# A change to a kernel

A Trainium2 kernel in raw Bass. Each change is traced through the code before it is run; then its result is given, and at the end why.

## The inputs

From the reference program:

~~~python
D_MODEL = 1024
BATCH = 1
SEQ = 1024
DEPTH = 1
DEC_BATCH = 8
DEC_SEQ = 8
PAST_LEN = 2048
PAGE_SIZE = 128
HEAD_DIM = 64
A_WIDTH = D_MODEL // 2
N_HEADS_A = A_WIDTH // HEAD_DIM
IDX_HEADS = 4
IDX_DIM = 64
IDX_SCALE = (IDX_HEADS * IDX_DIM) ** -0.5
ATT_SCALE = HEAD_DIM ** -0.5
TOPK_MAX = 256
Q_BLOCK = 128
REL_BUCKETS = 32
REL_MAX_DIST = 128
HEAD_B = 64
B_WIDTH = D_MODEL // 2
N_HEADS_B = B_WIDTH // HEAD_B
D_DECAY = 64
D_AAA = 64
D_GATE = 128
GN_EPS = 64e-5
D_FF = 4 * D_MODEL
RMS_EPS = 1e-6
RWKV_SPLIT = (B_WIDTH, D_DECAY, B_WIDTH, B_WIDTH, D_AAA, D_GATE)
RWKV_COLS = 3 * B_WIDTH + D_DECAY + D_AAA + D_GATE
RWKV_OFF = 3 * A_WIDTH + IDX_HEADS * IDX_DIM + IDX_DIM + IDX_HEADS
SPLIT_SIZES = (A_WIDTH, A_WIDTH, A_WIDTH, IDX_HEADS * IDX_DIM, IDX_DIM, IDX_HEADS, RWKV_COLS, D_MODEL, D_MODEL)
N_COLS = RWKV_OFF + RWKV_COLS + 2 * D_MODEL
kernel_name = 'hybrid_dsa_rwkv7_gated_step'
~~~

The reference program's inputs, by name, type and shape:

~~~text
x_prompt: float32 [1, 1024, 1024]
x_sample: float32 [8, 8, 1024]
cache_k: float32 [160, 128, 8, 64]
cache_v: float32 [160, 128, 8, 64]
cache_idx_k: float32 [160, 128, 64]
state_wkv: float32 [8, 8, 64, 64]
state_shift: float32 [8, 1024]
page_table: int32 [8, 16]
rel_bias: float32 [32, 8]
norm_mix: float32 [1024]
w_in: float32 [1024, 5700]
rwkv_mu: float32 [1792]
rwkv_w0: float32 [512]
rwkv_w2: float32 [64, 512]
rwkv_a0: float32 [512]
rwkv_a2: float32 [64, 512]
rwkv_g2: float32 [128, 512]
rwkv_k_k: float32 [512]
rwkv_k_a: float32 [512]
rwkv_r_k: float32 [8, 64]
rwkv_ln_w: float32 [512]
rwkv_ln_b: float32 [512]
w_branch_a: float32 [512, 1024]
w_branch_b: float32 [512, 1024]
w_out: float32 [1024, 1024]
norm_mlp: float32 [1024]
w_mlp_in: float32 [1024, 4096]
w_mlp_out: float32 [4096, 1024]
norm_final: float32 [1024]
~~~

## The kernel

This version passes the check below. Parts that the changes do not touch are left out, as marked.

~~~python
import itertools
from contextlib import ExitStack
import concourse.bass as bass
import numpy as np
from concourse import mybir
F32 = mybir.dt.float32
BF16 = mybir.dt.bfloat16
I32 = mybir.dt.int32
ALU = mybir.AluOpType
ACT = mybir.ActivationFunctionType
AX = mybir.AxisListType
ds = bass.ds
D = 1024
KO = D // 128
TP = 1024
NB, ST = 8, 8
TS = NB * ST
NT = TP + TS
NTX = NT + NB
PAST, PAGE = 2048, 128
NPG = PAST // PAGE
HA, DH = 8, 64
HP = HA // 2
# ... lines 24 to 26 left out
NEG = -1.0e30
W_Q, W_K, W_V, W_QI, W_KI, W_WI = 0, 512, 1024, 1536, 1792, 1856
W_RW = 1860
W_R, W_WD, W_RK, W_RV, W_AD, W_GD = (W_RW + o for o in (0, 512, 576, 1088, 1600, 1664))
W_GA, W_GB = 3652, 4676
B_QI, B_KI, B_R, B_RK, B_RV, B_LO, B_GD, B_Q, B_K, B_V, NBLK = 0, 2, 3, 7, 11, 15, 16, 17, 21, 25, 29
CH = [(0, 384), (384, 384), (768, 320)]
CHX = [(0, 384), (384, 384), (768, 328)]
class Prog:
    def __init__(self, nc, stack):
        self.nc, self.stack = nc, stack
# ... lines 38 to 43 left out
    def sb(self, name, shape, dt=F32, stack=None):
        return (stack or self.stack).enter_context(self.nc.sbuf_tensor(self._name(name), shape, dt))
    def ps(self, name, shape, stack):
        return stack.enter_context(self.nc.psum_tensor(self._name(name), shape, F32))
    def sem(self, name):
        self.sems.append(self.counts.enter_context(self.nc.semaphore(self._name(name))))
        return self.sems[-1]
    def stage(self, program, *args, **kw):
        self.sems = []
        with ExitStack() as self.counts:
            program(self.nc, self, *args, **kw)
            with self.nc.Block() as block:
                @block.sync
                def _(sp):
                    for s in self.sems:
                        sp.sem_clear(s)
    def dram(self, name, shape, dt=F32):
        return self.nc.dram_tensor(name, shape, dt, kind="Internal").ap()
class Chain:
    def __init__(self, eng, sem):
        self.eng, self.sem, self.n, self.seen = eng, sem, 0, 0
    def mark(self, ins):
        self.n += 1
        ins.then_inc(self.sem, 1)
    def wait(self):
        if self.seen < self.n:
            self.eng.wait_ge(self.sem, self.n)
            self.seen = self.n
    def done(self, ins):
        self.mark(ins)
        self.wait()
    def restart(self):
        assert self.seen == self.n, "wait before the loop, and at the end of its body"
        self.eng.sem_clear(self.sem)
        self.n = self.seen = 0
def constants(nc, p):
    p.ident = p.sb("ident", [128, 128])
    p.ones = p.sb("ones", [128, 128])
    p.halves = p.sb("halves", [128, 128])
    p.settled = {n: p.stack.enter_context(nc.semaphore("settled_" + n)) for n in ("sp", "pe", "dve")}
    s = p.sem("const_made")
    with nc.Block() as block:
        @block.gpsimd
        def _(pool):
            nc.gpsimd.memset(p.ident[:, :], 0.0).then_inc(s, 1)
            nc.gpsimd.memset(p.halves[:, :], 0.0).then_inc(s, 1)
            nc.gpsimd.memset(p.ones[:, :], 1.0).then_inc(s, 1)
            pool.wait_ge(s, 3)
            nc.gpsimd.affine_select(out=p.ident[:, :], in_=p.ident[:, :], compare_op=ALU.not_equal, fill=1.0,
                                    base=0, pattern=[[-1, 128]], channel_multiplier=1).then_inc(s, 1)
            pool.wait_ge(s, 4)
            nc.gpsimd.memset(p.halves[0:64, 0:64], 1.0).then_inc(s, 1)
            pool.wait_ge(s, 5)
            nc.gpsimd.memset(p.halves[64:128, 64:128], 1.0).then_inc(s, 1)
# ... lines 98 to 223 stand in the diff
    s = p.sem("neg_made")
    with nc.Block() as block:
        @block.gpsimd
        def _(pool):
            nc.gpsimd.memset(p.neg_p[:, :], 0.0).then_inc(s, 1)
            nc.gpsimd.memset(p.neg_s[:, :], 0.0).then_inc(s, 1)
            pool.wait_ge(s, 2)
            nc.gpsimd.affine_select(out=p.neg_p[:, :], in_=p.neg_p[:, :], compare_op=ALU.is_ge, fill=NEG, base=0,
                                    pattern=[[-1, 128]], channel_multiplier=1).then_inc(s, 1)
            v = p.neg_s[:, :].rearrange("p (b j) -> p b j", b=NB)
            nc.gpsimd.affine_select(out=v, in_=v, compare_op=ALU.is_ge, fill=NEG, base=0,
                                    pattern=[[-ST, NB], [-1, ST]], channel_multiplier=1).then_inc(s, 1)
            pool.wait_ge(s, 4)
            nc.gpsimd.affine_select(out=v, in_=v, compare_op=ALU.is_ge, fill=NEG, base=ST - 1,
                                    pattern=[[ST, NB], [0, ST]], channel_multiplier=-1).then_inc(s, 1)
            pool.wait_ge(s, 5)
def project_score_select(nc, p, w_in, rel_bias, one_hot, idxk_prompt, idxk_sample, cache_idx_k, page_table, shift_prompt,
                         shift_sample):
# ... lines 242 to 249 stand in the diff
    rel = sb("relu_dots", [128, RING, 512])
    pt = sb("page_ids", [1, NB * NPG], I32)
    pages = sb("idx_pages", [128, NB, NPG * 64])
    kt = sb("idx_keys_T", [128, 2, TP])
    qw = sb("qi_and_weights", [128, 2 * IH, TS])
# ... lines 255 to 257 left out
    last = sb("last_rows", [1 + NB, D])
# ... lines 259 to 268 left out
    eb = sb("bias_by_distance", [128, HA, NW])
    B = p.ps("first_banks", [128, 8, 512], own)
    kn = p.kw_rows
    names = ("made", "kept", "kw_stored", "q_stored", "ki_in", "qw_in", "pt_in", "last_turned", "last_kept", "last_out",
             "h_kept", "nb_in", "nb_wide", "nb_made", "nb_sub", "nb_kept", "kw_turned", "kw_rows", "idxk_out", "dotted",
# ... lines 274 to 288 stand in the diff
    NU = len(units)
    tiles = [(j, 128, p.sc[:, S_OFF[i]:S_OFF[i] + (i + 1) * 128]) for j, i in enumerate(SEARCHED)]
    tiles.append((nj - 1, TS, p.ss[0:TS, :]))
    BY_ACT = [g for g in range(NPG) if g % 3 == 2]
    BY_SP = [g for g in range(NPG) if g % 3 != 2]
    CHUNK, NEW, ITEM, PASTS, BATCH = 4.9, 46.0, 0.75, 84.0, 5.0
    def load_page(eng, b, g, by):
        page = eng.value_load(pt[0:1, b * NPG + g:b * NPG + g + 1], min_val=0, max_val=cache_idx_k.shape[0] - 1)
        eng.dma_start(pages[:, b, g * 64:g * 64 + 64], cache_idx_k[ds(page, 1), :, :].rearrange("a p d -> (a p) d"))\
            .then_inc(page_in[b][by], 16)
    with own, nc.Block() as block:
# ... lines 300 to 309 stand in the diff
            def key_pages():
                yield 0.0
                sp.wait_ge(S["pt_in"], 16)
                for n, (b, g) in enumerate((b, g) for b in range(NB) for g in BY_SP):
                    yield 1.1 * n
                    load_page(sp, b, g, 0)
            def once():
# ... lines 317 to 327 left out
                for e in range(2):
                    sp.dma_start(ki[64 * e:64 * e + 64, :], p.proj[B_KI, 0:64, 0:NT]).then_inc(S["ki_in"], 16)
# ... lines 330 to 338 left out
                for h in range(IH):
                    for e in range(2):
                        src = p.proj[B_QI + h // 2, 64 * (h % 2):64 * (h % 2) + 64, TP:NT]
                        sp.dma_start(qw[64 * e:64 * e + 64, h, :], src).then_inc(S["qw_in"], 16)
                    src = p.proj[B_KI, 64 + h:65 + h, TP:NT].to_broadcast([128, TS])
                    sp.dma_start(qw[:, IH + h, :], src).then_inc(S["qw_in"], 16)
                yield PASTS + NB * BATCH + 20.0
                sp.dma_start(p.h_d.rearrange("k p t -> p k t"), p.hT[:, :, 0:NT]).then_inc(S["h_kept"], 16)
# ... lines 347 to 351 left out
            sp.wait_ge(S["h_kept"], 16)
# ... lines 353 to 356 left out
        def _(pe):
            MM = nc.tensor.matmul
            def project():
                loads = [0] * SLOTS
                for n, (parts, width, _) in enumerate(blocks):
                    loads[n % SLOTS] += len(parts)
                    wk = w[:, n % SLOTS, :].rearrange("p (k c) -> p k c", k=KO)
                    for c, (t0, m) in enumerate(CHX):
                        q = 3 * n + c
                        for half in range(2):
                            yield CHUNK * (q + 0.5 * half)
                            if c == 0 and half == 0:
                                pe.wait_ge(w_ready[n % SLOTS], 16 * loads[n % SLOTS])
                            if half == 0 and q >= 2:
                                pe.wait_ge(S["kept"], q - 1)
# ... lines 372 to 374 left out
                        ins.then_inc(S["made"], 1)
            def bias():
# ... lines 377 to 390 left out
            def turn_kw():
                for g in range(3):
                    yield 17.0 + 1.2 * g
                    if g == 0:
                        pe.wait_ge(S["kept"], 3)
# ... lines 396 to 402 left out
            def dots_new():
                for u, (i, h, c, n) in enumerate(units):
                    yield NEW + ITEM * u
                    if u == 0:
                        pe.wait_ge(S["ki_in"], 32)
                        pe.wait_ge(S["kept"], 9)
# ... lines 409 to 459 left out
        def _(act):
            def keep():
                for n, (_, width, blk) in enumerate(blocks):
                    m_ = n - 3
                    for c, (t0, m) in enumerate(CHX):
# ... lines 465 to 467 left out
                        if n == 0:
                            dst = kw[:, :]
                        elif n < 3:
                            dst = qi[:, n - 1, :]
                        else:
                            dst = stage[:, m_ % 2, :]
# ... lines 474 to 509 left out
        def _(dve):
# ... lines 511 to 524 left out
            for g in range(3):
# ... lines 526 to 528 left out
                src = B[0:r, g % 2, 0:a * 128].rearrange("p (a c) -> p a c", a=a)[:, :, 0:68]
# ... lines 530 to 625 left out
def rwkv_constants():
# ... lines 627 to 634 left out
    half = lambda m: np.concatenate([m[0:64, 0:64], m[0:64, 0:64]], 0)
    quad = lambda m: np.concatenate([m[0:32, 0:32]] * 4, 0)
    eye = np.eye(128, dtype=np.float32)
    parts = {"tri": np.concatenate([half(strict), half(incl)] * 2, 1),
# ... lines 639 to 651 left out
def rwkv(nc, p, a, wkv_prompt, wkv_sample, const_d):
    own = ExitStack()
    w_in = a["w_in"]
    def sb(name, shape, dt=F32):
        return p.sb(name, shape, dt, stack=own)
    _, at = rwkv_constants()
# ... lines 658 to 680 left out
    x, xt = xx[:, :, 0, :, :], xx[:, :, 1, :, :]
    pm = sb("masked_product", [128, 2, 8, 32])
    xw = sb("XT_of_chunks", [128, 2 * NI, CK])
    rows = sb("k_b_v_rows", [128, 4, 3, 128])
# ... lines 685 to 704 left out
    GB, TB, AVB, WXB, EB, SB, YB = 0, 1, 2, 3, 4, 6, 7
# ... lines 706 to 720 left out
    S = {n: p.sem("rw_" + n) for n in (*ROUND, "once_in", "lora_act", "lora_dve", "pool", "dve", "h_in", "gate_made",
                                       "gate_kept")}
    gate_w = [p.sem(f"rw_gate_w{b}") for b in range(2)]
    gate_out = [p.sem(f"rw_gate_out{b}") for b in range(2)]
    HS = [slice(64 * h, 64 * h + 64) for h in range(2)]
# ... lines 726 to 733 left out
    with own, nc.Block() as block:
        @block.sync
        def _(sp):
# ... lines 737 to 759 left out
            def load_states(i):
                if i:
                    sp.wait_ge(S["out_s"], i * 32)
                for h in range(2):
                    src = a["state_wkv"][:, 2 * i + h, :, :].rearrange("b v k -> v b k")
# ... lines 765 to 785 left out
        def _(pool):
            ch = Chain(pool, S["pool"])
            ch.done(nc.gpsimd.memset(eps_gn[:, :], 64e-5))
            ch.done(nc.gpsimd.memset(xw[:, :, :], 0.0))
            for i in range(HP):
                if i:
                    pool.wait_ge(S["round_made"], i)
                for x_, d, n in ((raw[0], dif[0], "raw_r"), (raw[2], dif[2], "raw_v")):
                    pool.wait_ge(S[n], i * 16 + 16)
                    for o, i0, i1 in mix_parts(x_, d):
                        nc.gpsimd.tensor_tensor(o, i0, i1, ALU.subtract).then_inc(S["pool_dif"], 1)
                    nc.gpsimd.tensor_scalar(d[:, 0:1], x_[:, 0:1], -1.0, None, ALU.mult).then_inc(S["pool_dif"], 1)
        @block.tensor
        def _(pe):
# ... lines 800 to 889 left out
            def turn(i, t):
                if t:
                    pe.wait_ge(S["rows_kept"], i * 2 * NI + 2 * t)
                tok = slice(t * 128, t * 128 + 128)
                for n, src in enumerate((kt[:, tok], bt[:, tok], v[:, tok], ar[:, 0, tok])):
                    ins = nc.tensor.transpose(B[:, TB, n * 128:n * 128 + 128], src, p.ident[:, :])
                ins.then_inc(S["turned"], 1)
# ... lines 897 to 1112 left out
        def _(act):
# ... lines 1114 to 1117 left out
            def load_gate(n):
                m = n % (2 * KO)
                col = W_GA + m * 128 if m < KO else W_GB + (m - KO) * 128
# ... lines 1121 to 1176 left out
            def keep_values(i, g):
                act.wait_ge(S["av_made"], i * 4 + g + 1)
                src = B[:, AVB, (g % 2) * 256:(g % 2) * 256 + 256].rearrange("p (j c) -> p j c", j=4)
# ... lines 1180 to 1200 left out
            def keep_y(i, g):
                act.wait_ge(S["rp_kept"], i * 4 + g + 1)
                dst = y[:, g * 256:g * 256 + 256].rearrange("p (t e c) -> p e t c", t=2, e=2)
# ... lines 1204 to 1260 left out
        def _(dve):
# ... lines 1262 to 1327 left out
            def keep_x(i, L, l):
                eye = const("eye32").rearrange("p (o c) -> p o c", o=1).to_broadcast([128, 8, 32])
                if l == 0:
                    dve.wait_ge(S["p_kept"], i * 2 * LV + L + 1)
                    ch.mark(V.tensor_tensor(x[:, L, :, :], pm[:, L, :, :], eye, ALU.add))
                dve.wait_ge(S["x_made"], i * (2 * LV + 2) + 2 * l + L + 1)
                if l == 0:
                    V.tensor_tensor(xt[:, L, :, :], B[:, XB[L], 256:512].rearrange("p (n c) -> p n c", n=8), eye, ALU.add)\
                        .then_inc(S["x_kept"], 1)
                elif l < LV - 1:
                    to = xx[:, L, :, :, :].rearrange("p a n c -> p (a n) c")
                    V.tensor_tensor(to, to, B[:, XB[L], :].rearrange("p (n c) -> p n c", n=16), ALU.add)\
                        .then_inc(S["x_kept"], 1)
                else:
                    for e in range(2):
                        q = Q[2 * e]
                        ch.mark(V.tensor_tensor(x[q, L, :, :], x[q, L, :, :],
                                                B[q, XB[L], 0:256].rearrange("p (n c) -> p n c", n=8), ALU.add))
                    V.tensor_tensor(xt[:, L, :, :], xt[:, L, :, :],
                                    B[:, XB[L], 256:512].rearrange("p (n c) -> p n c", n=8), ALU.add)\
                        .then_inc(S["x_kept"], 1)
# ... lines 1349 to 1488 left out
BUCKETS, MAX_DIST = 32, 128
NE, NW = 383, 384
SCALE = DH ** -0.5
def bucket_one_hot():
# ... lines 1493 to 1496 left out
    one = (np.arange(BUCKETS)[:, None] == b[None, :]).astype(np.float32)
    return np.ascontiguousarray(one[:, ::-1])
def weave(*streams):
    ahead = [[next(s), n, s] for n, s in enumerate(streams)]
    while ahead:
        first = min(ahead)
# ... lines 1503 to 1509 left out
def attention(nc, p, k_prompt, v_prompt, k_sample, v_sample, cache_k, cache_v, page_table):
    own = ExitStack()
    def sb(name, shape, dt=F32):
        return p.sb(name, shape, dt, stack=own)
# ... lines 1514 to 1522 left out
    NQ, QP = 4, NPG // 4
    W = QP * PAGE
# ... lines 1525 to 1537 left out
    T = p.ps("turn_ps", [128, 512], own)
# ... lines 1539 to 1542 left out
    OS, BK = M[:, 0:128], M[:, 128:256]
# ... lines 1544 to 1554 left out
    S = {n: p.sem("at_" + n) for n in names}
    k_in = [p.sem(f"at_k_in{j}") for j in range(2)]
    v_in = [p.sem(f"at_v_in{j}") for j in range(NQ)]
    HS = [slice(64 * h, 64 * h + 64) for h in range(2)]
# ... lines 1559 to 1564 left out
        cut = sorted({0, f, n} | {c for c, _ in P_CHUNKS[t]})
        return [(a, b, a >= f) for a, b in zip(cut, cut[1:])]
    with own, nc.Block() as block:
# ... lines 1568 to 1629 left out
        def _(pool):
            nc.gpsimd.memset(p.near_k[:, :], 0.0).then_inc(S["near_zero"], 1)
            pool.wait_ge(S["near_zero"], 1)
            nc.gpsimd.memset(mk[:, :], 0.0).then_inc(S["mk_zero"], 1)
            pool.wait_ge(S["mk_zero"], 1)
            nc.gpsimd.memset(pr[:, NPG, :], 0.0).then_inc(S["pr_zero"], 1)
            pool.wait_ge(S["pr_zero"], 1)
            pool.wait_ge(S["bias_in"], 16 * (1 + HA))
            for u in range(2 * NI * HP):
                i, t, h = u // (2 * NI), (u // 2) % NI, u % 2
                if u >= 3:
                    pool.wait_ge(S["kept"], u - 2)
                w = min(256, (t + 1) * 128)
                nc.gpsimd.tensor_tensor(mb[:, u % 3, 0:w], p.mask[:, M_OFF[t + 1] - w:M_OFF[t + 1]],
                                        p.near[:, 2 * i + h, 256 - w:256], ALU.add).then_inc(S["mixed"], 1)
# ... lines 1645 to 1811 left out
        def _(act):
# ... lines 1813 to 1820 left out
            def keep_turned(i, key):
                n = i * NTURN + number[key]
                act.wait_ge(S["turned"], n + 1)
                if key[0] in "vk":
# ... lines 1825 to 1830 left out
                    dst, src = rows[0:w, 4 * key[1]:4 * key[1] + a, :], T[0:w, 0:a * 128]
                    src = src.rearrange("p (a c) -> p a c", a=a)
                else:
# ... lines 1834 to 1839 left out
                    dst, src = pt[:, m % 8, 0:w], T[:, 0:w]
                nc.scalar.copy(dst, src).then_inc(S["turn_kept"], 1)
            def exp(u):
# ... lines 1843 to 1846 left out
                nc.scalar.activation(lg[:, u % 4, 0:n], lg[:, u % 4, 0:n], ACT.Exp, bias=ng[:, s:s + 1],
                                     accum_out=sm[:, s:s + 1]).then_inc(S["exped"], 1)
# ... lines 1849 to 1879 left out
            def probs():
# ... lines 1881 to 1884 left out
                for b in range(NB):
                    yield b + 1.0
                    act.wait_ge(S["max_made"], b + 1)
                    nc.scalar.activation(ls[:, b % 2, :], ls[:, b % 2, :], ACT.Exp, bias=ngs[:, b % 2:b % 2 + 1],
                                         accum_out=sms[:, b % 2:b % 2 + 1]).then_inc(S["s_exped"], 1)
# ... lines 1890 to 1898 left out
        def _(dve):
# ... lines 1900 to 1940 left out
                V.tensor_scalar(ng[:, s:s + 1], mx[:, h, 0:1], last, -1.0, ALU.max, ALU.mult).then_inc(S["kept"], 1)
# ... lines 1942 to 1982 left out
            def mask(b, j):
# ... lines 1984 to 1995 left out
                V.tensor_tensor_reduce(out=ls[:, s, j * W:j * W + W], in0=X[:, :], in1=mk[:, j * W:j * W + W],
                                       scale=1.0, scalar=NEG, op0=ALU.add, op1=ALU.max, accum_out=mxs[:, s, j:j + 1])\
# ... lines 1998 to 2017 left out
            def attend():
                for b in range(NB):
# ... lines 2020 to 2036 left out
                    V.tensor_scalar(ar[:, :], OS, ris[:, s:s + 1], None, ALU.mult).then_inc(S["rows"], 1)
                    yield b + 1.46
                    dve.wait_ge(S["back"], b + 1)
                    for h in range(2):
                        src = BK[HS[h], :].rearrange("p (c r) -> p c r", c=HP)[:, :, h * ST:h * ST + ST]
                        V.tensor_copy(p.att_t[HS[h], :, TP + b * ST:TP + b * ST + ST], src).then_inc(S["done"], 1)
# ... lines 2043 to 2045 left out
class Halves:
    SLOTS, SUMS = 3, 2
# ... lines 2048 to 2056 left out
        self.ps = p.ps(f"ps_{tag}", [128, 2, 3, 512], own)
        self.w_in = [p.sem(f"w_in_{tag}{s}") for s in range(self.SLOTS)]
        self.made, self.by_act, self.by_dve = (p.sem(f"{n}_{tag}") for n in ("made", "kept_act", "kept_dve"))
        self.summed = p.sem("summed_" + tag)
        self.chain = p.sem("chain_" + tag)
# ... lines 2062 to 2068 left out
        order = self.BY_ACT if on_act else [s for s in self.STEPS if not keep or s not in self.BY_ACT]
        n = 2 * order.index(step) + c + 1
        return (self.by_act, act + n) if on_act else (self.by_dve, dve + n)
    def load(self, eng, u, src, m1, m2):
        s = u % self.SLOTS
        if u >= self.SLOTS:
            eng.wait_ge(self.made, 14 * (u - self.SLOTS + 1))
        k = src.shape[0] // 128
        for n, m in enumerate((m1, m2)):
            eng.dma_start(self.w[:, s, 0:k, 128 * n:128 * n + 128],
                          src[:, m:m + 128].rearrange("(k p) c -> p k c", p=128)).then_inc(self.w_in[s], 16)
# ... lines 2080 to 2083 left out
    def sum_weights(self, dve, ch, u):
        V = self.nc.vector
        a11, a12, a21, a22, s1, s2, s4 = self.sides(u)
        dve.wait_ge(self.w_in[u % self.SLOTS], 32 * (u // self.SLOTS + 1))
# ... lines 2088 to 2090 left out
        V.tensor_tensor(s4, a12, s2, ALU.subtract).then_inc(self.summed, 1)
    def multiply(self, pe, u, right, before=None):
# ... lines 2093 to 2097 left out
        pe.wait_ge(self.w_in[u % self.SLOTS], 32 * (u // self.SLOTS + 1))
        for step in self.STEPS:
            if step == "P5":
                pe.wait_ge(self.summed, u + 1)
            for c in range(2):
# ... lines 2103 to 2112 left out
                ins.then_inc(self.made, 1)
    def out(self, eng, u, step, c):
        eng.wait_ge(self.made, self.nth_made(u, step, c))
# ... lines 2116 to 2123 left out
    def keep_by_act(self, act, u, rows, steps=BY_ACT):
        for step in steps:
            for c in range(2):
                self.nc.scalar.copy(self.target(step, rows, c), self.out(act, u, step, c)).then_inc(self.by_act, 1)
    def add_by_dve(self, dve, u, step, rows):
        for c in range(2):
            ps = self.out(dve, u, step, c)
# ... lines 2131 to 2133 left out
            self.nc.vector.tensor_tensor(to, to, ps, ALU.add).then_inc(self.by_dve, 1)
# ... lines 2135 to 2138 left out
def merge_and_mlp(nc, p, x1, w_a, w_b, w_out, gain, w_1, w_2):
    own = ExitStack()
    H2, R, LO, HI = KO // 2, FF // D, slice(0, 544), slice(544, 1088)
    A, BR, OUT, ML = 0, H2, 2 * H2, 3 * H2
    N = ML + R * KO
# ... lines 2144 to 2150 left out
    rs = p.sb("squares_then_rstd", [128, NT], stack=own)
    g = p.sb("gain", [128, KO], stack=own)
    eps = p.sb("eps", [128, 1], stack=own)
    sq = p.ps("squares_ps", [128, 2, 512], own)
# ... lines 2155 to 2161 left out
    rw_in, x_in, g_in, eps_set, a_sums, b_sums, a_gated, m_ready, hm_made, x_sums, squared, sq_added, summed, rooted, \
        rstd, h_ready = (p.sem("mm_" + n) for n in (
            "rw_in", "x_in", "g_in", "eps_set", "a_sums", "b_sums", "a_gated", "m_ready", "hm_made", "x_sums", "squared",
            "sq_added", "summed", "rooted", "rstd", "h_ready"))
    gate_in = [p.sem(f"mm_gate_in{n}") for n in range(2)]
    with own, nc.Block() as block:
        @block.sync
        def _(sp):
            for u in range(2 * H2):
                j = u % H2
                d.load(sp, u, w_a if u < H2 else w_b, j * 128, (j + H2) * 128)
# ... lines 2173 to 2175 left out
                    else:
                        sp.wait_ge(m_ready, 2 * (u - 2 - H2) + 2)
                for n in range(2):
                    sp.dma_start(gate[:, 2 * (u % 2) + n, :], p.gate_d[KO * (u // H2) + j + H2 * n])\
                        .then_inc(gate_in[u % 2], 16)
# ... lines 2181 to 2186 stand in the diff
            for j in range(H2):
                d.load(sp, OUT + j, w_out, j * 128, (j + H2) * 128)
                if j == 2:
                    sp.wait_ge(d.made, 14 * OUT)
                    sp.dma_start(x1[:, KO - 3:KO, :], p.xt_d[KO - 3:KO].rearrange("k p t -> p k t")).then_inc(x_in, 16)
            for r in range(R):
                for j in range(H2):
                    d.load(sp, ML + r * KO + j, w_1, r * D + j * 128, r * D + (j + H2) * 128)
                for j in range(H2):
                    d.load(sp, ML + r * KO + H2 + j, w_2[r * D:r * D + D, :], j * 128, (j + H2) * 128)
        @block.gpsimd
        def _(pool):
            nc.gpsimd.memset(eps[:, :], 1e-6).then_inc(eps_set, 1)
            nc.gpsimd.memset(rs[:, :], 0.0).then_inc(eps_set, 1)
        @block.tensor
        def _(pe):
# ... lines 2203 to 2210 left out
            def norm_sums():
                pe.wait_ge(sq_added, 4 * KO)
                for c in range(4):
                    if c >= 2:
                        pe.wait_ge(rooted, c - 1)
                    nc.tensor.matmul(sq[:, c % 2, 0:272], p.ones[:, :], rs[:, 272 * c:272 * c + 272], start=True,
                                     stop=True).then_inc(summed, 1)
# ... lines 2218 to 2240 left out
        def _(act):
# ... lines 2242 to 2247 left out
            act.wait_ge(g_in, 16)
            def scaled(n):
                nc.scalar.mul(hm[:, n, :], x1[:, n, :], g[:, n:n + 1]).then_inc(hm_made, 1)
            n_sq = 0
            for j in range(H2):
# ... lines 2253 to 2256 left out
                for n in (j, j + H2):
                    for c in range(4):
                        if n_sq >= 2:
                            act.wait_ge(sq_added, n_sq - 1)
                        nc.scalar.activation(sq[:, c % 2, 0:272], x1[:, n, 272 * c:272 * c + 272], ACT.Square)\
                            .then_inc(squared, 1)
                        n_sq += 1
            def roots():
                act.wait_ge(eps_set, 1)
                for c in range(4):
                    act.wait_ge(summed, c + 1)
                    nc.scalar.activation(rs[:, 272 * c:272 * c + 272], sq[:, c % 2, 0:272], ACT.Sqrt, bias=eps[:, 0:1],
                                         scale=1.0 / D).then_inc(rooted, 1)
# ... lines 2270 to 2277 left out
        def _(dve):
# ... lines 2279 to 2353 left out
            for r in range(R):
                for j in range(H2):
# ... lines 2356 to 2359 left out
                    if r == 0 and j == 0:
                        for c in range(4):
                            dve.wait_ge(rooted, c + 1)
                            a = rs[:, 272 * c:272 * c + 272]
                            V.reciprocal(a, a).then_inc(rstd, 1)
                    d.add_by_dve(dve, u, "P3", rows)
                    dve.wait_ge(*d.nth_kept(u, "P3", 1))
                    if r == 0 and j == 0:
                        dve.wait_ge(rstd, 4)
# ... lines 2369 to 2384 left out
            dve.wait_ge(*d.nth_kept(N - 1, "P4", 1))
def norm_rows_out(nc, p, x, gain, y_prompt, y_sample):
    own = ExitStack()
    rows = p.sb("y_rows", [128, 4, D], stack=own)
    gain_rows = p.sb("gain_of_columns", [128, D], stack=own)
    sq = p.sb("squares", [128, 2, D], stack=own)
    ss, rt, rv = (p.sb(n, [128, NI + 1], stack=own) for n in ("sum_of_squares", "root", "root_inverse"))
    eps = p.sb("eps", [128, 1], stack=own)
    ps = p.ps("y_ps", [128, 4, D], own)
    gain_in, eps_set, turned, squared, rooted, chain, kept = (
        p.sem("yo_" + n) for n in ("gain_in", "eps_set", "turned", "squared", "rooted", "chain", "kept"))
# ... lines 2396 to 2398 left out
    N = NI + 1
    W = [128] * NI + [TS]
    with own, nc.Block() as block:
        @block.gpsimd
        def _(pool):
            nc.gpsimd.memset(eps[:, :], 1e-6).then_inc(eps_set, 1)
        @block.tensor
        def _(pe):
            for n in range(N):
                if n >= 4:
                    pe.wait_ge(kept, n - 3)
                for k in range(KO):
                    ins = nc.tensor.transpose(ps[0:W[n], n % 4, k * 128:k * 128 + 128],
                                              x[:, k, n * 128:n * 128 + W[n]], p.ident[:, :])
                ins.then_inc(turned, 1)
        @block.scalar
        def _(act):
            def square(n):
                act.wait_ge(turned, n + 1)
                nc.scalar.activation(sq[0:W[n], n % 2, :], ps[0:W[n], n % 4, :], ACT.Square,
                                     accum_out=ss[0:W[n], n:n + 1]).then_inc(squared, 1)
            square(0)
            act.wait_ge(eps_set, 1)
            for n in range(N):
                if n + 1 < N:
                    square(n + 1)
                act.wait_ge(squared, n + 1)
                nc.scalar.activation(rt[0:W[n], n:n + 1], ss[0:W[n], n:n + 1], ACT.Sqrt, bias=eps[0:W[n], 0:1],
                                     scale=1.0 / D).then_inc(rooted, 1)
        @block.vector
        def _(dve):
            ch = Chain(dve, chain)
            dve.wait_ge(gain_in, 16)
            for n in range(N):
                dve.wait_ge(rooted, n + 1)
                ch.done(nc.vector.reciprocal(rv[0:W[n], n:n + 1], rt[0:W[n], n:n + 1]))
                if n >= 4:
                    dve.wait_ge(out[n % 4], 16 * (n // 4))
                nc.vector.scalar_tensor_tensor(out=rows[0:W[n], n % 4, :], in0=ps[0:W[n], n % 4, :],
                                               scalar=rv[0:W[n], n:n + 1], in1=gain_rows[0:W[n], :], op0=ALU.mult,
                                               op1=ALU.mult).then_inc(kept, 1)
        @block.sync
        def _(sp):
            sp.dma_start(gain_rows[:, :], bass.AP(gain.tensor, 0, [[0, 128], [1, D]])).then_inc(gain_in, 16)
            for n in range(N):
                sp.wait_ge(kept, n + 1)
                dst = yp[n * 128:n * 128 + 128, :] if n < NI else ys
                sp.dma_start(dst, rows[0:W[n], n % 4, :]).then_inc(out[n % 4], 16)
            for s in range(4):
                sp.wait_ge(out[s], 16 * len(range(s, N, 4)))
def hybrid_step(nc, a, o, const_d, one_hot):
    stack = ExitStack()
    p = Prog(nc, stack)
    p.proj = p.dram("proj_T", (NBLK, 128, NTX))
    p.xt_d = p.dram("x_T", (KO, 128, NT))
    p.h_d = p.dram("h_T", (KO, 128, NT))
    p.bias_d = p.dram("bias_by_distance_d", (HA, 128, NW))
    p.rw_d = p.dram("rwkv_out_T", (HP, 128, NT))
    p.gate_d = p.dram("gates_T", (2 * KO, 128, NT))
    p.msk_d = p.dram("mask_of_sample", (NB, 2 * ST, NKS), BF16)
    with stack:
# ... lines 2460 to 2465 stand in the diff
            p.ss = p.sb("scores_sample", [TS, NKS], stack=first)
# ... lines 2467 to 2474 stand in the diff
        p.att_t = p.sb("att_T", [128, HP, NT])
        with ExitStack() as seen:
            p.near = p.sb("near", [128, HA, 256], stack=seen)
            p.near_k = p.sb("near_of_sample", [128, 128 + ST], stack=seen)
            p.stage(attention, o["k_prompt"], o["v_prompt"], o["k_sample"], o["v_sample"], a["cache_k"], a["cache_v"],
                    a["page_table"])
        x1 = p.sb("x1", [128, KO, NT])
        p.stage(merge_and_mlp, x1, a["w_branch_a"], a["w_branch_b"], a["w_out"], a["norm_mlp"], a["w_mlp_in"],
                a["w_mlp_out"])
        p.stage(norm_rows_out, x1, a["norm_final"], o["y_prompt"], o["y_sample"])
_INS = ["x_prompt", "x_sample", "cache_k", "cache_v", "cache_idx_k", "state_wkv", "state_shift", "page_table",
        "rel_bias", "norm_mix", "w_in", "rwkv_mu", "rwkv_w0", "rwkv_w2", "rwkv_a0", "rwkv_a2", "rwkv_g2", "rwkv_k_k",
        "rwkv_k_a", "rwkv_r_k", "rwkv_ln_w", "rwkv_ln_b", "w_branch_a", "w_branch_b", "w_out", "norm_mlp",
        "w_mlp_in", "w_mlp_out", "norm_final"]
_OUTS = {"y_prompt": (1, TP, D), "y_sample": (NB, ST, D), "k_prompt": (1, TP, HA, DH), "v_prompt": (1, TP, HA, DH),
         "idxk_prompt": (1, TP, 64), "wkv_prompt": (1, 8, 64, 64), "shift_prompt": (1, D),
         "k_sample": (NB, ST, HA, DH), "v_sample": (NB, ST, HA, DH), "idxk_sample": (NB, ST, 64),
         "wkv_sample": (NB, 8, 64, 64), "shift_sample": (NB, D)}
def kernel(**inputs):
# ... lines 2494 to 2499 left out
    for name in _INS:
        arr = _np.ascontiguousarray(inputs[name])
        arrays[f"in_{name}"] = arr
        args[name] = nc.dram_tensor(f"in_{name}", arr.shape, _mybir.dt.from_np(arr.dtype), kind="ExternalInput").ap()
    arrays["rwkv_constants"], _ = rwkv_constants()
    arrays["bucket_one_hot"] = bucket_one_hot()
    consts = [nc.dram_tensor(n, arrays[n].shape, F32, kind="ExternalInput").ap()
              for n in ("rwkv_constants", "bucket_one_hot")]
    outs = {n: nc.dram_tensor(f"out_{n}", shape, F32, kind="ExternalOutput").ap() for n, shape in _OUTS.items()}
# ... lines 2509 to 2511 left out
~~~

## The check

Each version is built for the chip and then run in the instruction-level simulator with its race detector on. The run must end, and the outputs must be finite and agree with the reference within bounds. A version can fail by a data race, a semaphore race, a deadlock, NaN or inf, wrong values, a read of memory that it has not written, or a refusal by the build. The simulator fills memory that was never written with NaN and refuses most reads of bytes that still belong to an earlier tile.

## Change 1, to the kernel above

~~~diff
--- before.py
+++ after.py
@@ -98,126 +98,138 @@
             pool.wait_ge(s, 6)
 def settle(p, eng, name):
     eng.sem_inc(p.settled[name])
-def load_x(nc, p, x_prompt, x_sample, state_shift):
-    own = ExitStack()
-    xn = p.sb("x_rows", [128, 2, D], stack=own)
-    ps = p.ps("xT_ps", [128, 2, 2, 512], own)
-    x_in = [p.sem(f"x_in{b}") for b in range(2)]
-    turned, kept = p.sem("x_turned"), p.sem("xT_kept")
-    moved = [p.sem("x_moved_by_act"), p.sem("x_moved_by_dve")]
-    xt_d = p.xt_d.rearrange("k p t -> p k t")
-    xp = x_prompt.rearrange("b t d -> (b t) d")
-    xs = x_sample.rearrange("b t d -> (b t) d")
-    with own, nc.Block() as block:
-        @block.sync
-        def _(sp):
-            def load(n, b):
-                sp.dma_start(xn[:, b, :], xp[ds(n * 128, 128), :]).then_inc(x_in[b], 16)
-            load(0, 0)
-            load(1, 1)
-            with sp.Fori(1, 4) as i:
-                for b in range(2):
-                    sp.wait_ge(turned, i * 2 + (b - 1))
-                    load(i * 2 + b, b)
-            sp.wait_ge(turned, 7)
-            sp.dma_start(xn[0:TS, 0, :], xs).then_inc(x_in[0], 16)
-            sp.dma_start(xn[TS:TS + NB, 0, :], state_shift).then_inc(x_in[0], 16)
-            sp.wait_ge(moved[0], 9)
-            sp.wait_ge(moved[1], 9)
-            sp.dma_start(xt_d, p.hT[:, :, 0:NT]).then_inc(kept, 16)
-            sp.wait_ge(kept, 16)
-        @block.tensor
-        def _(pe):
-            def turn(n, b, rows):
-                if not (isinstance(n, int) and n < 2):
-                    pe.wait_ge(moved[0], n - 1)
-                    pe.wait_ge(moved[1], n - 1)
-                for k in range(KO):
-                    ins = nc.tensor.transpose(ps[:, b, k // 4, (k % 4) * 128:(k % 4) * 128 + rows],
-                                              xn[0:rows, b, k * 128:(k + 1) * 128], p.ident[0:rows, 0:rows])
-                ins.then_inc(turned, 1)
-            for b in range(2):
-                pe.wait_ge(x_in[b], 16)
-                turn(b, b, 128)
-            with pe.Fori(1, 4) as i:
-                for b in range(2):
-                    pe.wait_ge(x_in[b], i * 16 + 16)
-                    turn(i * 2 + b, b, 128)
-            pe.wait_ge(x_in[0], 96)
-            turn(8, 0, TS + NB)
-        def evacuate(eng, copy, half):
-            def one(n, b, rows):
-                eng.wait_ge(turned, n + 1)
-                src = ps[:, b, half, :].rearrange("p (k t) -> p k t", k=4)[:, :, 0:rows]
-                copy(p.hT[:, half * 4:half * 4 + 4, ds(n * 128, rows)], src).then_inc(moved[half], 1)
-            with eng.Fori(0, 4) as i:
-                for b in range(2):
-                    one(i * 2 + b, b, 128)
-            one(8, 0, TS + NB)
-        @block.scalar
-        def _(act):
-            evacuate(act, nc.scalar.copy, 0)
-        @block.vector
-        def _(dve):
-            evacuate(dve, nc.vector.tensor_copy, 1)
-def norm_t(nc, p, x, gain, out=None):
-    own = ExitStack()
-    out = x if out is None else out
-    sq = p.sb("squares", [128, 4, 384], stack=own)
-    rs = p.sb("rstd", [128, 3, 384], stack=own)
-    ps = p.ps("sumsq_ps", [128, 3, 512], own)
-    g = p.sb("gain", [128, KO], stack=own)
-    eps = p.sb("eps", [128, 1], stack=own)
-    g_in, squared, summed, rooted, chain = (p.sem(n) for n in ("gain_in", "squared", "summed", "rooted", "norm_chain"))
-    with own, nc.Block() as block:
-        @block.sync
-        def _(sp):
-            with nc.allow_non_contiguous_dma(reason="one gain per channel"):
-                sp.dma_start(g[:, :], gain.rearrange("(k p) -> p k", p=128)).then_inc(g_in, 16)
-        @block.gpsimd
-        def _(pool):
-            nc.gpsimd.memset(eps[:, :], 1e-6).then_inc(g_in, 1)
-        @block.scalar
-        def _(act):
-            act.wait_ge(g_in, 17)
-            n = 0
-            for c, (t0, w) in enumerate(CH):
-                for k in range(KO):
-                    if n >= 4:
-                        act.wait_ge(summed, n - 3)
-                    nc.scalar.activation(sq[:, n % 4, 0:w], x[:, k, t0:t0 + w], ACT.Square).then_inc(squared, 1)
-                    n += 1
-            for c, (t0, w) in enumerate(CH):
-                act.wait_ge(summed, (c + 1) * KO)
-                nc.scalar.activation(rs[:, c, 0:w], ps[:, c, 0:w], ACT.Sqrt, bias=eps[:, 0:1],
-                                     scale=1.0 / D).then_inc(rooted, 1)
-        @block.tensor
-        def _(pe):
-            n = 0
-            for c, (t0, w) in enumerate(CH):
-                for k in range(KO):
-                    pe.wait_ge(squared, n + 1)
-                    nc.tensor.matmul(ps[:, c, 0:w], p.ones[:, :], sq[:, n % 4, 0:w], start=(k == 0),
-                                     stop=(k == KO - 1)).then_inc(summed, 1)
-                    n += 1
-        @block.vector
-        def _(dve):
-            chain_ = Chain(dve, chain)
-            dve.wait_ge(g_in, 17)
-            for c, (t0, w) in enumerate(CH):
-                dve.wait_ge(rooted, c + 1)
-                chain_.done(nc.vector.reciprocal(rs[:, c, 0:w], rs[:, c, 0:w]))
-                for k in range(KO):
-                    chain_.mark(nc.vector.scalar_tensor_tensor(
-                        out=out[:, k, t0:t0 + w], in0=x[:, k, t0:t0 + w], scalar=g[:, k:k + 1],
-                        in1=rs[:, c, 0:w], op0=ALU.mult, op1=ALU.mult))
-            chain_.wait()
 NI = TP // 128
 SEARCHED = [i for i in range(NI) if (i + 1) * 128 > TOPK]
 S_OFF = {i: sum((j + 1) * 128 for j in SEARCHED if j < i) for i in SEARCHED}
 S_ALL = sum((i + 1) * 128 for i in SEARCHED)
 M_OFF = [sum((j + 1) * 128 for j in range(i)) for i in range(NI + 1)]
 NKS = PAST + TS
+def load_and_norm(nc, p, x_prompt, x_sample, state_shift, gain, w_in):
+    own = ExitStack()
+    RING = 4
+    xr = p.sb("x_rows", [128, RING, D], stack=own)
+    hr = p.sb("h_rows", [128, 2, D], stack=own)
+    sq = p.sb("squares", [128, D], stack=own)
+    xt = p.sb("xT", [128, 2, KO, 128], stack=own)
+    ss, rt, rv = (p.sb(n, [128, NI + 1], stack=own) for n in ("sum_of_squares", "root", "root_inverse"))
+    g, eps = p.sb("gain", [128, KO], stack=own), p.sb("eps", [128, 1], stack=own)
+    hp, xp_ = p.ps("hT_ps", [128, 2, D], own), p.ps("xT_ps", [128, 2, D], own)
+    g_in, eps_set, squared, rooted, chain, scaled, h_turned, h_kept, x_turned, x_kept = (p.sem("ln_" + n) for n in (
+        "g_in", "eps_set", "squared", "rooted", "chain", "scaled", "h_turned", "h_kept", "x_turned", "x_kept"))
+    x_in = [p.sem(f"ln_x_in{n}") for n in range(RING)]
+    xt_d = p.xt_d.rearrange("k p t -> p k t")
+    xp, xs = x_prompt.rearrange("b t d -> (b t) d"), x_sample.rearrange("b t d -> (b t) d")
+    N, W = NI + 1, [128] * NI + [TS]
+    with own, nc.Block() as block:
+        @block.sync
+        def _(sp):
+            for n in range(NI):
+                if n >= RING:
+                    sp.wait_ge(scaled, n - RING + 1)
+                    sp.wait_ge(x_turned, n - RING + 1)
+                sp.dma_start(xr[:, n % RING, :], xp[n * 128:n * 128 + 128, :]).then_inc(x_in[n % RING], 16)
+                if n == 1:
+                    with nc.allow_non_contiguous_dma(reason="one gain per channel"):
+                        sp.dma_start(g[:, :], gain.rearrange("(k p) -> p k", p=128)).then_inc(g_in, 16)
+            sp.wait_ge(scaled, NI - RING + 1)
+            sp.wait_ge(x_turned, NI - RING + 1)
+            sp.dma_start(xr[0:TS, NI % RING, :], xs).then_inc(x_in[NI % RING], 16)
+            sp.dma_start(xr[TS:TS + NB, NI % RING, :], state_shift).then_inc(x_in[NI % RING], 16)
+            for n, (parts, _, _) in enumerate(projection_blocks(w_in)[0:W_SLOTS]):
+                for c0, src in parts:
+                    dst = p.w_pr[:, n, :].rearrange("p (k c) -> p k c", k=KO)[:, :, c0:c0 + src.shape[1]]
+                    sp.dma_start(dst, src.rearrange("(k p) c -> p k c", p=128)).then_inc(p.w_ready[n], 16)
+        @block.gpsimd
+        def _(pool):
+            nc.gpsimd.memset(eps[:, :], 1e-6).then_inc(eps_set, 1)
+        @block.tensor
+        def _(pe):
+            def turn_h(n):
+                pe.wait_ge(scaled, n + 1)
+                if n >= 2:
+                    pe.wait_ge(h_kept, 2 * n - 2)
+                for k in range(KO):
+                    ins = nc.tensor.transpose(hp[:, n % 2, k * 128:k * 128 + W[n]], hr[0:W[n], n % 2, k * 128:k * 128 + 128],
+                                              p.ident[0:W[n], 0:W[n]])
+                ins.then_inc(h_turned, 1)
+            def turn_x(n):
+                r = W[n] if n < NI else TS + NB
+                pe.wait_ge(x_in[n % RING], 16 * (n // RING + 1) + (16 if n == NI else 0))
+                if n >= 2:
+                    pe.wait_ge(x_kept, 2 * n - 2)
+                for k in range(KO):
+                    ins = nc.tensor.transpose(xp_[:, n % 2, k * 128:k * 128 + r], xr[0:r, n % RING, k * 128:k * 128 + 128],
+                                              p.ident[0:r, 0:r])
+                ins.then_inc(x_turned, 1)
+            for n in range(N):
+                turn_x(n)
+                turn_h(n)
+        @block.scalar
+        def _(act):
+            def square(n):
+                act.wait_ge(x_in[n % RING], 16 * (n // RING + 1) + (16 if n == NI else 0))
+                if n:
+                    act.wait_ge(squared, n)
+                nc.scalar.activation(sq[0:W[n], :], xr[0:W[n], n % RING, :], ACT.Square,
+                                     accum_out=ss[0:W[n], n:n + 1]).then_inc(squared, 1)
+            def keep_x(n):
+                act.wait_ge(x_turned, n + 1)
+                if n >= 2:
+                    act.wait_ge(p.x_stored[n % 2], 16 * (n // 2))
+                for half in range(2):
+                    src = xp_[:, n % 2, half * 512:half * 512 + 512].rearrange("p (k t) -> p k t", k=4)
+                    nc.scalar.copy(xt[:, n % 2, 4 * half:4 * half + 4, 0:W[n]], src[:, :, 0:W[n]]).then_inc(x_kept, 1)
+                if n == NI:
+                    src = xp_[:, n % 2, :].rearrange("p (k t) -> p k t", k=KO)[:, :, TS:TS + NB]
+                    nc.scalar.copy(p.hT[:, :, NT:NTX], src).then_inc(x_kept, 1)
+                act.wait_ge(x_kept, 2 * n + 2)
+                act.dma_start(xt_d[:, :, n * 128:n * 128 + W[n]], xt[:, n % 2, :, 0:W[n]]).then_inc(p.x_stored[n % 2], 16)
+            act.wait_ge(eps_set, 1)
+            for n in range(N):
+                square(n)
+                act.wait_ge(squared, n + 1)
+                nc.scalar.activation(rt[0:W[n], n:n + 1], ss[0:W[n], n:n + 1], ACT.Sqrt, bias=eps[0:W[n], 0:1],
+                                     scale=1.0 / D).then_inc(rooted, 1)
+                if n:
+                    keep_x(n - 1)
+            keep_x(NI)
+            act.wait_ge(x_kept, 2 * N + 1)
+            act.wait_ge(p.x_stored[0], 16 * (NI // 2 + 1))
+            act.wait_ge(p.x_stored[1], 16 * (NI // 2))
+        @block.vector
+        def _(dve):
+            V = nc.vector
+            ch = Chain(dve, chain)
+            def scale(n):
+                dve.wait_ge(rooted, n + 1)
+                ch.done(V.reciprocal(rv[0:W[n], n:n + 1], rt[0:W[n], n:n + 1]))
+                if n >= 2:
+                    dve.wait_ge(h_turned, n - 1)
+                V.tensor_scalar(hr[0:W[n], n % 2, :], xr[0:W[n], n % RING, :], rv[0:W[n], n:n + 1], None, ALU.mult)\
+                    .then_inc(scaled, 1)
+            def keep_h(n):
+                dve.wait_ge(h_turned, n + 1)
+                for half in range(2):
+                    src = hp[:, n % 2, half * 512:half * 512 + 512].rearrange("p (k t) -> p k t", k=4)[:, :, 0:W[n]]
+                    gains = g[:, 4 * half:4 * half + 4].rearrange("p (k o) -> p k o", o=1).to_broadcast([128, 4, W[n]])
+                    V.tensor_tensor(p.hT[:, 4 * half:4 * half + 4, n * 128:n * 128 + W[n]], src, gains, ALU.mult)\
+                        .then_inc(h_kept, 1)
+            scale(0)
+            dve.wait_ge(g_in, 16)
+            for n in range(N):
+                if n + 1 < N:
+                    scale(n + 1)
+                keep_h(n)
+            dve.wait_ge(h_kept, 2 * N)
+W_SLOTS = 4
+def projection_blocks(w_in):
+    def col(c, n=128):
+        return [(0, w_in[:, c:c + n])]
+    blocks = [(col(W_KI, 68), 68, B_KI)] + [(col(W_QI + 128 * j), 128, B_QI + j) for j in range(2)]
+    for c, b in ((W_R, B_R), (W_RK, B_RK), (W_RV, B_RV), (W_Q, B_Q), (W_K, B_K), (W_V, B_V)):
+        blocks += [(col(c + 128 * j), 128, b + j) for j in range(4)]
+    blocks += [(col(W_GD), 128, B_GD), ([(0, w_in[:, W_WD:W_WD + 64]), (64, w_in[:, W_AD:W_AD + 64])], 128, B_LO)]
+    return blocks
 def causal_masks(nc, p, stack):
     p.neg_p = p.sb("causal_neg", [128, 128], stack=stack)
     p.neg_s = p.sb("sample_neg", [TS, TS], stack=stack)
@@ -242,8 +254,8 @@
     own = ExitStack()
     def sb(name, shape, dt=F32):
         return p.sb(name, shape, dt, stack=own)
-    SLOTS, RING = 4, 4
-    w = sb("w_pr", [128, SLOTS, KO * 128])
+    SLOTS, RING = W_SLOTS, 4
+    w, w_ready = p.w_pr, p.w_ready
     stage = sb("stage_pr", [128, 2, NTX])
     qi, kw = sb("qi", [128, 2, NTX]), sb("kw", [68, NTX])
     ki = sb("ki", [128, NT])
@@ -274,15 +286,9 @@
              "relued", "added", "pages_turned", "kt_made", "staged", "past_dotted", "weighed", "summed", "backed",
              "scores_kept", "chain", "s_mask", "m_kept")
     S = {n: p.sem("ps_" + n) for n in names}
-    w_ready = [p.sem(f"ps_w_in{s}") for s in range(SLOTS)]
     stored = [p.sem(f"ps_stored{s}") for s in range(2)]
     page_in = [[p.sem(f"ps_page_in{b}_{by}") for by in ("sp", "act")] for b in range(NB)]
-    def col(c, n=128):
-        return [(0, w_in[:, c:c + n])]
-    blocks = [(col(W_KI, 68), 68, B_KI)] + [(col(W_QI + 128 * j), 128, B_QI + j) for j in range(2)]
-    for c, b in ((W_R, B_R), (W_RK, B_RK), (W_RV, B_RV), (W_Q, B_Q), (W_K, B_K), (W_V, B_V)):
-        blocks += [(col(c + 128 * j), 128, b + j) for j in range(4)]
-    blocks += [(col(W_GD), 128, B_GD), ([(0, w_in[:, W_WD:W_WD + 64]), (64, w_in[:, W_AD:W_AD + 64])], 128, B_LO)]
+    blocks = projection_blocks(w_in)
     NBK = len(blocks)
     units = [(i, h, c, min(512, (i + 1) * 128 - c)) for i in SEARCHED for h in range(IH)
              for c in range(0, (i + 1) * 128, 512)] + [(NI, h, 0, TS) for h in range(IH)]
@@ -300,10 +306,9 @@
         @block.sync
         def _(sp):
             def weights():
-                for n, (parts, _, _) in enumerate(blocks):
-                    yield -1.0 if n < SLOTS else 3 * CHUNK * (n - SLOTS + 1) + 0.2
-                    if n >= SLOTS:
-                        sp.wait_ge(S["made"], 3 * (n - SLOTS + 1))
+                for n, (parts, _, _) in list(enumerate(blocks))[SLOTS:]:
+                    yield 3 * CHUNK * (n - SLOTS + 1) + 0.2
+                    sp.wait_ge(S["made"], 3 * (n - SLOTS + 1))
                     for c0, src in parts:
                         dst = w[:, n % SLOTS, :].rearrange("p (k c) -> p k c", k=KO)[:, :, c0:c0 + src.shape[1]]
                         sp.dma_start(dst, src.rearrange("(k p) c -> p k c", p=128)).then_inc(w_ready[n % SLOTS], 16)
@@ -2181,6 +2186,8 @@
                 if u == 0:
                     sp.dma_start(rw_t, p.rw_d.rearrange("c p t -> p c t")).then_inc(rw_in, 16)
                 if u == 2:
+                    sp.wait_ge(p.x_stored[0], 16 * (NI // 2 + 1))
+                    sp.wait_ge(p.x_stored[1], 16 * (NI // 2))
                     sp.dma_start(x1[:, 0:KO - 3, :], p.xt_d[0:KO - 3].rearrange("k p t -> p k t")).then_inc(x_in, 16)
                     with nc.allow_non_contiguous_dma(reason="one gain per channel"):
                         sp.dma_start(g[:, :], gain.rearrange("(k p) -> p k", p=128)).then_inc(g_in, 16)
@@ -2460,6 +2467,8 @@
         p.stage(constants)
         p.mask = p.sb("mask", [128, M_OFF[-1]], BF16)
         with ExitStack() as first:
+            p.w_ready = [p.stack.enter_context(nc.semaphore(f"w_first{n}")) for n in range(W_SLOTS)]
+            p.x_stored = [p.stack.enter_context(nc.semaphore(f"x_stored{n}")) for n in range(2)]
             p.hT = p.sb("hT", [128, KO, NTX], stack=first)
             p.kw_rows = p.sb("kw_rows", [128, NI + 1, 68], stack=first)
             p.sc = p.sb("scores", [128, S_ALL], stack=first)
@@ -2467,8 +2476,8 @@
             p.lo = p.sb("lower_end", [128, len(SEARCHED) + 1], stack=first)
             p.hi = p.sb("upper_end", [128, len(SEARCHED) + 1], stack=first)
             p.stage(causal_masks, first)
-            p.stage(load_x, a["x_prompt"], a["x_sample"], a["state_shift"])
-            p.stage(norm_t, p.hT, a["norm_mix"])
+            p.w_pr = p.sb("w_pr", [128, W_SLOTS, KO * 128], stack=first)
+            p.stage(load_and_norm, a["x_prompt"], a["x_sample"], a["state_shift"], a["norm_mix"], a["w_in"])
             p.stage(project_score_select, a["w_in"], a["rel_bias"], one_hot, o["idxk_prompt"], o["idxk_sample"],
                     a["cache_idx_k"], a["page_table"], o["shift_prompt"], o["shift_sample"])
         p.stage(rwkv, a, o["wkv_prompt"], o["wkv_sample"], const_d)
~~~

### Trace

1. The diff by hunk.
- `load_x` and `norm_t` go. `load_and_norm` arrives with SBUF `xr` (4 slots), `hr` (2), `sq` (1), `xt` (2), small columns, PSUM `hp` and `xp_`, and ten semaphores plus `x_in[4]`. It also issues the first four weight loads.
- `W_SLOTS` and `projection_blocks` become module level.
- `project_score_select` takes `p.w_pr` and `p.w_ready`; its SP stream starts at block 4.
- `merge_and_mlp` gains two SP waits on `p.x_stored`.
- `hybrid_step` makes six lasting semaphores and `p.w_pr`, and calls the merged stage.

2. PSUM extent. `hp` is [128, 2, 1024] fp32, 8 KiB; `xp_` is the same. Together they are 16 KiB, exactly eight banks. Each slot is two banks and each 128-column transpose stays in one bank. The stage has no other PSUM tensor. SBUF: `xr` 16 KiB, `hr` 8, `sq` 4, `xt` 8, beside `hT` 34.25, scores about 25, `w_pr` 16, mask 9; the sum is near 125 KiB, far from 208. In the projection stage `w_pr` merely changes owner.

3. Input ring. Can a reload overwrite live rows? Load n=4 into slot 0 waits `scaled` 1 and `x_turned` 1. `scaled` 1 means DVE read row block 0 after `rooted` 1, which follows ACT's square of it. Load 7 waits 4 and 4. The last load into slot 0 waits `NI - RING + 1` = 5 of each, so block 4 is finished. All three readers are covered.

4. Counts of `x_in[0]`: block 0 gives 16, block 4 gives 32, and block 8 issues two DMAs, giving 64. Readers ask 16, 32, and 16*(2+1)+16 = 64. The two last DMAs share a semaphore, but only the full sum is awaited, which is what the Trainium skill on DMA requires. DVE does not wait `x_in` itself; `rooted` carries the order from ACT. Could block 4 satisfy a wait meant for block 0? It is issued after both waiters passed.

5. ACT statistics. `square(n)` waits `squared` n before rewriting the single `sq`; the root waits `squared` n+1 before reading `ss`, and `eps_set` is waited. Columns n differ per trip. For n=8 only 64 rows are used throughout: square, root, reciprocal, scale.

6. DVE scale. `ch.done` waits out the reciprocal before `rv` is used as pointer scalar, answering the stale-scalar hazard the Trainium skill gives for VectorE. Slot reuse: n=2 waits `h_turned` 1, n=8 waits 7, so `hr` slot 0's block 6 has been turned. PE waits `scaled` n+1 before reading `hr`.

7. PE and `hp`. Turn n=2 waits `h_kept` 2, both halves of block 0; n=8 waits 14, both halves of block 6. DVE waits `h_turned` n+1, signalled by the last of eight in-order transposes. PE writes one pair of banks while DVE reads the other. The multiply has one PSUM input and one SBUF broadcast [128, 4, W], legal on VectorE.

8. PE and `xp_`. Turn n=2 waits `x_kept` 2, n=8 waits 14: blocks 0 to 6 give exactly 14. The extra increment at n=8 comes last. At n=8, 72 rows are turned; columns 0:64 go to `xt` and 64:72 to `hT[:, :, 1088:1096]`, so the unnormalised shift rows land where the old code placed them. Columns 72 and up of each group are never read by these copies. The shift copy spans two banks in one read, which the Trainium skill permits.

9. The `xt` stores. `keep_x(n)` waits `x_kept` 2n+2 before its DMA: 2 at n=0, 18 at n=8, the second half copy each time. Is the 18 ambiguous when 19 increments exist? The nineteenth belongs to a later ACT instruction, and the ScalarE queue is strict FIFO, so 18 includes both halves. Slot reuse waits `x_stored[n%2]` 16*(n//2): n=2 asks 16, n=8 asks 64. Stores per slot are five and four, giving 80 and 64, equal to the final waits.

10. Does the order of queues lock? PE turns x0, then h0 after ACT root 0 and DVE scale 0. PE turns x1; ACT runs square 1, root 1, then keeps x0. DVE scales 1 and keeps h0. PE x2 needs keep x0, met; h2 needs scale 2, whose root 2 follows keep x0 on ACT. The middle trip has the same form: of PE, ACT's keep of n-1 needs only turn_x(n-1), which PE issues before turn_h(n-1). SP's load 4 needs turn x0 and scale 0, and ACT asks for it only at square 4. At n=8, `keep_x(8)` needs turn_x(8), not turn_h(8). DVE's `g_in` wait is met by the DMA after load 1. No cycle appears.

11. End of stage and clears. Last values: `scaled` 9 seen by PE, `h_turned` 9 by DVE, `h_kept` 18 by DVE, `x_turned` 9 and `x_kept` 19 by ACT, `rooted` 9 by DVE, `squared` 9 by ACT, `x_in` and `g_in` by consumers. The clears come in a later Block and touch only `self.sems`. `w_ready` and `x_stored` are entered on `p.stack` directly, so they are not in that list and keep their values.

12. Weights across stages. SP issues blocks 0 to 3 with one part each, 16 per semaphore, and nobody waits in that stage. Could the projection read them early? PE waits `w_ready[n % SLOTS]` at 16 times its own accumulated `loads`, first value 16. Block 4 then waits `made` 3 and raises slot 0 to 32, as PE counts; the two-part last block adds 32 on both sides. `p.w_pr` is allocated in `first`, outside the stage's `own`, so the outstanding DMAs do not overlap memory reused by `ki` or `qi`. The sliced `enumerate` keeps n starting at 4.

13. Residual reload. SP waits `x_stored` 80 and 64 before reading `p.xt_d[0:KO-3]`; the last three rows are read later on the same SP after the same waits. `xt_d` is written whole: eight blocks of 128 and one of 64, 1088 columns. The value is unnormalised x, and `hT` holds x times 1/sqrt(mean+eps) times gain, matching the removed computation.

14. Names: `NI`, `TS`, `KO` precede the function; `W_SLOTS` and `projection_blocks` resolve when it is called. The only printed callers of `load_x` and `norm_t` are replaced.

15. Weighing. No fault was found. The riskiest access is the weight DMA left in flight over a stage boundary into `p.w_pr`; `pe.wait_ge(w_ready[n % SLOTS], 16 * loads[n % SLOTS])` on an uncleared semaphore closes it. Remaining doubt lies in how the Block end treats outstanding DMAs, which the printed lines do not show. A pass is the forecast.

Verdict before the run: it passes the check (chance of passing: 86 in 100).

### Result

The version passed the check.

## Why change 1 passed

A near version failed with a data race:

~~~text
RaceCondition: Single-core race (core 0)
WRITE(page_ids) without proper synchronization with prior op READ(xT) that updates x_stored1 to 64, but this WRITE only waited on x_stored1 >= 48. Both are SDMA packets (numbered per (queue, engine) ring, over the whole run, in the order their producers registered them): prior is packets on HWDGE queue of Activation (qActDynamicHW) engines 0,1,2,3,4,5,6,7,8,9,10,11,12,13,14,15 (#7 on engine 0); current is packets on HWDGE queue of SP (qSPDynamicHW) engines 0 (#15 on engine 0): different DMA queues, and nothing but a waited semaphore orders packets across queues. Remedy: wait the earlier DMA's  [cut]
[cut]
~~~

From that version to this one:

~~~diff
--- before.py
+++ after.py
@@ -195,4 +195,6 @@
             keep_x(NI)
             act.wait_ge(x_kept, 2 * N + 1)
+            act.wait_ge(p.x_stored[0], 16 * (NI // 2 + 1))
+            act.wait_ge(p.x_stored[1], 16 * (NI // 2))
         @block.vector
         def _(dve):
~~~

The easiest place to break is the end of `load_and_norm`. ACT issues the `xt_d` stores from `xt`, which belongs to `own`, so its bytes are free for the next stage once the stage ends. `x_stored` outlives the stage, and `merge_and_mlp` waits for 80 and 64 before it reads `p.xt_d`. Those late waits guard the DRAM rows and do nothing for the SBUF source.

This version closes the gap with ACT's last lines, `act.wait_ge(p.x_stored[0], 16 * (NI // 2 + 1))` and `act.wait_ge(p.x_stored[1], 16 * (NI // 2))`. They ask for 80 (blocks 0, 2, 4, 6, 8) and 64 (blocks 1, 3, 5, 7).

The near version lacks exactly those two lines. Its highest ACT wait on slot 1 is then 48, in `keep_x(7)`. The message says the same: the READ of `xT` that raises `x_stored1` to 64 had been waited on only to 48 when SP's DMA wrote `page_ids`. The allocation of `page_ids` over `xT` bytes is shown by the message.

The deciding rule comes from the message and the DMA skill page: across queues only a waited completion semaphore orders transfers. The weight loads may cross the boundary because `p.w_pr` lives in `first`, and PE waits for `w_ready`.

On a chip. No chip run of this version is shown, and a pass in the simulator leaves that open.

The trace in hindsight. The forecast was right. Step 9 counted the final `x_stored` waits as 80 and 64 but stopped at "equal to the final waits". It never said that `xt` is released with `own` and reused by the next stage, which is what those waits protect. Step 15 ranked the weight load as riskiest; step 12 had closed it soundly. Step 15's doubt about the Block end and outstanding DMAs is settled for the simulator: the near run shows that the Block end did not order the store before the `page_ids` write.

To carry over. When a stage issues DMA stores from a buffer of its own and their semaphore is made to outlive it, check that an engine waits for the last store before the stage ends; a later wait before reading the DRAM copy does not protect the SBUF source.
